# A change to a kernel

A Trainium2 kernel in Tile. Each change is traced through the code before it is run; then its result is given, and at the end why.

## The inputs

From the reference program:

~~~python
D_MODEL = 1024
BATCH = 1
SEQ = 1024
DEPTH = 2
DEC_BATCH = 1
DEC_SEQ = 64
PAST_LEN = 256
CHUNK = 64
N_MIXERS = 2
N_POOL = (DEPTH + 1) // 2
N_HGRN = DEPTH // 2
POOL_WINDOWS = (2, 4, 8, 16)
POOL_GROUPS = len(POOL_WINDOWS)
POOL_GW = D_MODEL // POOL_GROUPS
POOL_CACHE = min(max(POOL_WINDOWS) - 1, PAST_LEN)
HG_HEAD_DIM = 128
HG_HEADS = D_MODEL // HG_HEAD_DIM
D_FF = 2816
CONV_W = 3
EPS = 1e-6
kernel_name = 'pool_hgrn2_convffn_stream_step'
F32 = jnp.float32
_drawn_inputs = setup_inputs
def setup_inputs(seed: int = 0) -> dict:
    key = jax.random.key(seed)
    ks = jax.random.split(key, 18)
    n = jax.random.normal
    D, F = D_MODEL, D_FF
    return {
        'x_prompt': n(ks[0], (BATCH, SEQ, D), F32),
        'x_sample': n(ks[1], (DEC_BATCH, DEC_SEQ, D), F32),
        'state_pool': n(ks[2], (N_POOL, DEC_BATCH, POOL_CACHE, D), F32),
        'state_hgrn': 0.5 * n(ks[3], (N_HGRN, DEC_BATCH, HG_HEADS, HG_HEAD_DIM, HG_HEAD_DIM), F32),
        'state_ffn_conv': n(ks[4], (DEPTH, DEC_BATCH, CONV_W - 1, F), F32),
        'norm_mix_g': 1.0 + 0.02 * n(ks[5], (DEPTH, D), F32),
        'pool_w': n(ks[6], (N_POOL, POOL_GROUPS, POOL_GW, POOL_GW), F32) * POOL_GW ** -0.5,
        'pool_scale': 1.0 + 0.1 * n(ks[7], (N_POOL, D), F32),
        'hgrn_w_in': n(ks[8], (N_HGRN, D, 4 * D), F32) * D ** -0.5,
        'hgrn_lb_logits': 0.1 * n(ks[9], (DEPTH, D), F32),
        'hgrn_norm_g': 1.0 + 0.02 * n(ks[10], (N_HGRN, D), F32),
        'hgrn_w_out': n(ks[11], (N_HGRN, D, D), F32) * D ** -0.5,
        'norm_ffn_g': 1.0 + 0.02 * n(ks[12], (DEPTH, D), F32),
        'ffn_w_up': n(ks[13], (DEPTH, D, 2 * F), F32) * D ** -0.5,
        'ffn_conv_w': n(ks[14], (DEPTH, CONV_W, F), F32) * CONV_W ** -0.5,
        'ffn_conv_b': 0.01 * n(ks[15], (DEPTH, F), F32),
        'ffn_w_down': n(ks[16], (DEPTH, F, D), F32) * F ** -0.5,
        'norm_out_g': 1.0 + 0.02 * n(ks[17], (D,), F32),
    }
def setup_inputs(seed=0):
    import zlib
    import numpy as np
    out = dict(_drawn_inputs(seed))
    spreads = {}
    factors = {'hgrn_norm_g': 7.268, 'ffn_conv_b': 8.0, 'norm_out_g': 2.871}
    for name, (base, spread) in spreads.items():
        noise = np.random.default_rng([zlib.crc32(name.encode()), seed]).standard_normal(out[name].shape)
        drawn = base * np.exp(spread * noise) if base else spread * noise
        out[name] = __import__('jax').numpy.asarray(drawn.astype(out[name].dtype))
    for name, factor in factors.items():
        out[name] = (out[name] * factor).astype(out[name].dtype)
    return out
~~~

## The kernel

This version passes the check below. Parts that the changes do not touch are left out, as marked.

~~~python
from contextlib import ExitStack
import numpy as np
import concourse.bass as bass
import concourse.tile as tile
from concourse import mybir
from concourse._compat import with_exitstack
F32 = mybir.dt.float32
F32R = mybir.dt.float32r
I32 = mybir.dt.int32
U8 = mybir.dt.uint8
AF = mybir.ActivationFunctionType
ALU = mybir.AluOpType
AX = mybir.AxisListType
P = 128
D = 1024
ND = 8
NF = 22
H = 8
# ... lines 19 to 31 stand in the diff
NS = 64
CH = [(0, 384, 0), (384, 384, 0), (768, 256, 64)]
# ... lines 34 to 40 stand in the diff
PG_CW = 72
PG_CB = PG_CW + 2 * 3 * NF
PG_HIST = PG_CB + 2 * NF
PG_N = PG_HIST + 2 * 2 * NF
@with_exitstack
def trunk_kernel(ctx: ExitStack, tc: tile.TileContext, xtok, xs_tok, hist_tok, xf, par, gmix, pw, winm, ident_in,
                 masks_in, w_up, w_dn, w_in, w_out, s0, y_out, npool, nhg, nconv):
    nc = tc.nc
    PSUM = bass.MemoryType.PSUM
# ... lines 50 to 58 stand in the diff
    sp = sp_ctx.enter_context(tc.tile_pool(name="sp", bufs=1))
    pA = ctx.enter_context(tc.tile_pool(name="pA", bufs=3, space=PSUM))
    pB = ctx.enter_context(tc.tile_pool(name="pB", bufs=5, space=PSUM))
    def bankA(nm):
        return pA.tile([P, 512], F32, name=nm, tag="A")
    def bankB(nm):
# ... lines 65 to 124 stand in the diff
            self.make, self.prio, self.deps, self.tail = make, prio, list(deps), tail
            self.gen, self.ready, self.done, self.value = None, 0.0, None, None
            tasks.append(self)
        def when(self):
            t = self.ready
            for d, lag in self.deps:
                if d.done is None:
                    return None
                t = max(t, d.done + lag)
            return t
    def fill(t):
        n = int(t / 0.22)
        if n > 0:
            ps = bankB("fill")
# ... lines 139 to 145 stand in the diff
                if w is None:
                    continue
                if w <= now and (best is None or t.prio < best.prio):
                    best = t
                if soon is None or w < soon[0]:
                    soon = (w, t)
            if best is None:
                fill(min(soon[0] - now, now_max - now))
                now, best = soon
# ... lines 155 to 163 left out
    def mmc(n, passes=1):
        return passes * (n / 2.4 + 2.5) / 1e3
# ... lines 166 to 170 left out
    nc.scalar.activation(act0, act0, AF.Exp)
    prm = cons.tile([P, PG_N], F32, name="prm")
    ncv = [cons.tile([P, NF, 4], F32, name=f"ncv{l}") for l in range(2)]
# ... lines 174 to 179 stand in the diff
        return prm[:, base + i:base + i + 1]
    def rstd(ss, nb, nm):
        t = tiny.tile([P, 3, 4], F32, name=f"nt_{nm}", tag="newton")
        m, y, a = (t[:, i, :nb] for i in range(3))
        nc.vector.tensor_scalar(m, ss[0], 1.0 / ss[1], EPS, op0=ALU.mult, op1=ALU.add)
# ... lines 185 to 192 left out
        nc.vector.tensor_tensor(a, a, m, op=ALU.mult)
        nc.vector.scalar_tensor_tensor(y, a, 1.875, y, op0=ALU.add, op1=ALU.mult)
        return y
    def blocks(c):
        n = NCOL[c]
        return [(b * P, min(P, n - b * P)) for b in range((n + P - 1) // P)]
# ... lines 199 to 211 stand in the diff
            with tc.issue_after(last.ins):
                for d in range(ND):
                    nc.scalar.activation(x[c][:, d, :], x[c][:, d, :], AF.Copy, scale=col(gbase, d))
# ... lines 215 to 220 stand in the diff
            nc.tensor.transpose(pt[:w, i * P:(i + 1) * P], acc[:, o:o + w], ident)
        ss = tiny.tile([P, 4], F32, name=f"ss_{nm}", tag="ss")
        full = sum(1 for _, w in blk if w == P)
        if full < len(blk):
            nc.vector.memset(ss[:, :len(blk)], 1.0)
        nc.vector.tensor_reduce(ss[:, :full], pt[:, :full * P].rearrange("p (b f) -> p b f", f=P), axis=AX.X, op=ALU.add)
        for i, (o, w) in enumerate(blk):
            if w < P:
                nc.vector.tensor_reduce(ss[:w, i:i + 1], pt[:w, i * P:(i + 1) * P], axis=AX.X, op=ALU.add)
        r = rstd((ss[:, :len(blk)], D), len(blk), nm)
        yield 0.11 * len(blk), N_RSTD[kind]
# ... lines 232 to 239 stand in the diff
                on_pool = c < 2 or d in (2, 5)
                eng, r_ = (nc.gpsimd, rs) if on_pool else (nc.vector, pr)
                eng.tensor_tensor(x[c][:, d, :], x[c][:, d, :], r_[:, :n], op=ALU.mult)
                if c < 2 and d % 2 or c == 2 and (d % 2 == 0 or d == ND - 1):
# ... lines 244 to 254 stand in the diff
        nc.vector.tensor_tensor(lbt[:, 0], lg[:, 0], lg[:, 1], op=ALU.max)
        nc.vector.tensor_tensor(lbt[:, 1], lg[:, 0], lbt[:, 0], op=ALU.subtract)
        nc.vector.tensor_tensor(lbt[:, 2], lg[:, 1], lbt[:, 0], op=ALU.subtract)
        nc.scalar.activation(lbt[:, 1:3], lbt[:, 1:3], AF.Exp)
        nc.vector.tensor_tensor(lbt[:, 3], lbt[:, 1], lbt[:, 2], op=ALU.add)
        nc.vector.reciprocal(lbt[:, 3], lbt[:, 3])
        nc.vector.tensor_tensor(lbt[:, 1], lbt[:, 1], lbt[:, 3], op=ALU.mult)
        nc.vector.tensor_tensor(lbt[:, 2], lbt[:, 2], lbt[:, 3], op=ALU.mult)
# ... lines 263 to 269 stand in the diff
        toks.append(lst + ([(-1, NS)] if nsmp else []))
    def token_sums(c):
        lst = []
        for i, (t, w) in enumerate(toks[c]):
            if c == 1 and i < 2:
                xt = x[2].rearrange("p d n -> p (d n)")[:, i * D:(i + 1) * D]
            else:
                xt = sp.tile([P, D], F32, name=f"xt{t}", tag="xt", bufs=4)
            if t < 0:
                rows, k, var = NS, NS + 15, 2
                nc.sync.dma_start(xt[:NS], xs_tok)
                ld = nc.sync.dma_start(xt[NS:k], hist_tok)
            else:
                rows, var = (w, 1) if t == 0 else (w + 16, 0)
                k = rows
                ld = nc.sync.dma_start(xt[:rows], xtok[t + w - rows:t + w])
            lst.append((t, w, xt, rows, k, var))
        if c == 0:
# ... lines 288 to 294 stand in the diff
        for i, (t, w, xt, rows, k, var) in enumerate(lst):
            junk = hn_lo[c].rearrange("p d n -> p (d n)")[:, (i % 2) * D:(i % 2 + 1) * D]
            if c == 0 and i % 2:
                nc.vector.tensor_tensor_reduce(junk[:rows], xt[:rows], xt[:rows], 1.0, 0.0, ALU.mult, ALU.add, ss[:rows, i:i + 1])
            else:
                nc.scalar.activation(junk[:rows], xt[:rows], AF.Square, accum_out=ss[:rows, i:i + 1])
        if c == 0:
            nc.sync.dma_start(x[c], xf[c])
        else:
# ... lines 304 to 310 stand in the diff
            with tc.issue_after(ld.ins):
                load_ready()
        return lst, ss
        yield
    def pool_diffs(c, lst, ss):
        n, npmt = NCOL[c], CH[c][1]
        r = rstd((ss[:, :len(lst)], D), len(lst), f"p{c}")
        wr = []
        for i, (t, w, xt, rows, k, var) in enumerate(lst):
            if t < 0:
                continue
            wt = sp.tile([P, 4 * TW], F32, name=f"wr{t}", tag="wr", bufs=4)
            if i % 2:
                nc.scalar.activation(wt[:rows], wm[var][:rows], AF.Copy, scale=r[:rows, i:i + 1])
            else:
# ... lines 326 to 332 stand in the diff
                    nc.vector.scalar_tensor_tensor(xt[:rows], xt[:rows], r[:rows, i:i + 1], gB[:rows], op0=ALU.mult, op1=ALU.mult)
                    nc.scalar.dma_start(npool[1], xt[49:64])
                elif t == SEQ - 64:
                    nc.vector.scalar_tensor_tensor(gB[64:80], xt[64:80], r[64:80, i:i + 1], gB[64:80], op0=ALU.mult, op1=ALU.mult)
                    nc.scalar.dma_start(npool[0], gB[65:80])
        yield 0.0, L_WR[c]
        def diffs(d):
            pd = bankB(f"pd{c}_{d}")
            o = 0
            for i, (t, w, xt, rows, k, var) in enumerate(lst):
                wt = wm[var] if t < 0 else wr[i]
                nc.tensor.matmul(pd[:, o:o + w], xt[:k, d * P:(d + 1) * P], wt[:k, d // 2 * TW:d // 2 * TW + w], start=True, stop=True)
                o += w
            g = col(PG_MIX0, d)
            nc.scalar.activation(hn_hi[c][:, d, :npmt], pd[:, :npmt], AF.Copy, scale=g)
            nc.vector.scalar_tensor_tensor(hn_lo[c][:, d, :npmt], pd[:, :npmt], g, hn_hi[c][:, d, :npmt].bitcast(F32), op0=ALU.mult, op1=ALU.subtract)
            if npmt < n:
                split(hn_hi[c][:, d, npmt:], hn_lo[c][:, d, npmt:], pd[:, npmt:n], nc.vector)
        for d in range(ND):
            diffs(d)
            yield len(lst) * mmc(TW, 4), 0.0
        if c == 2:
            sp_ctx.close()
    def pool_mix(c):
# ... lines 357 to 471 stand in the diff
            nc.scalar.copy(masks[:, :, i * MW:(i + 1) * MW], mraw[:, :3 * MW].rearrange("p (l t) -> p l t", l=3))
        return
        yield
    def buf(nm, tag, bufs=2, w=NMAX):
        return gp.tile([P, w], F32, name=nm, tag=tag, bufs=bufs)
    S = {}
    def proj(h, c, stage, out, ks):
        n = NCOL[c]
# ... lines 480 to 496 stand in the diff
                nc.vector.tensor_tensor(q[:, NMAX:NMAX + n], q[:, NMAX:NMAX + n], ps[:, :n], op=ALU.mult)
                out["q"] = q
            elif k == 1:
                f = buf(f"f{h}_{c}", "f")
                kk = buf(f"k{h}_{c}", "k")
                nc.scalar.activation(f[:, :n], ps[:, :n], AF.Sigmoid)
                nc.scalar.activation(kk[:, :n], ps[:, :n], AF.Sigmoid, scale=-1.0)
                nc.scalar.activation(f[:, :n], f[:, :n], AF.Identity, bias=lbt[:, 4, h:h + 1], scale=lbt[:, 5, h:h + 1])
# ... lines 505 to 511 stand in the diff
                gt = buf(f"gt{h}_{c}", "gt")
                nc.scalar.activation(gt[:, :n], ps[:, :n], AF.Sigmoid)
                nc.vector.tensor_tensor(gt[:, :n], gt[:, :n], ps[:, :n], op=ALU.mult)
                out["gt"] = gt
            yield mmc(n, 3), 0.0
    def core(h, c, pr, stage):
# ... lines 518 to 524 left out
        nm = f"{h}_{c}"
        if smp:
            S[("s", h)] = gp.tile([P, P], F32, name=f"S0_{h}", tag="S0")
            nc.sync.dma_start(S[("s", h)], s0[h])
        def to_tokens(dst, src, nm2):
            pt = bankB(nm2)
            for i, (o, w) in enumerate(blk):
                nc.tensor.transpose(pt[:w, i * P:(i + 1) * P], src[:, o:o + w], ident)
# ... lines 533 to 545 stand in the diff
                lev = len(tl) - 1
                m = (n if lev < 6 else so) >> (lev + 1)
                o = sum(a.shape[-1] for a in tl[1:])
                two = tl[-1][:, :2 * m].rearrange("p (m two) -> p m two", two=2)
                nc.vector.tensor_tensor(tp[:, o:o + m], two[:, :, 0], two[:, :, 1], op=ALU.mult)
                tl.append(tp[:, o:o + m])
# ... lines 552 to 561 left out
        for lev in range(3):
            totals(2 * lev + 1)
            hh = 4 ** lev
# ... lines 565 to 585 left out
            for i, ps in enumerate(pls):
                r, num = blk[2 * i][1], min(2, nb - 2 * i)
                dst = at[:r, 2 * i * P:2 * i * P + num * r].rearrange("p (b m w) -> p b m w", b=num, w=4 * hh)
                src = ps[:r, :num * 3 * r // 2].rearrange("p (b e m w) -> p b e m w", b=num, e=2, w=3 * hh)
# ... lines 590 to 612 left out
        kt = slot(f"kt{nm}", "hr", 2)
# ... lines 614 to 636 left out
        stage[0] = 3
        yield nb * mmc(P, 4), LAT_STATE
# ... lines 639 to 645 stand in the diff
            if old[i] is not None:
                nc.tensor.matmul(po[:w, fs], qq[:, o:o + w], old[i], start=False, stop=True)
        for i, (o, w) in enumerate(blk):
# ... lines 649 to 655 stand in the diff
        stage[0] = 4
        yield nb * mmc(P, 8), LAT_RMS
        while "gt" not in pr:
            yield 0.0, 0.2
        gt = pr["gt"]
# ... lines 661 to 665 left out
        oh = slot(f"ogh{nm}", f"hh{c}", 2, F32R, n)
        ol = slot(f"ogl{nm}", f"hl{c}", 2, F32R, n)
        split(oh, ol, ogr[:, :n], nc.vector)
        stage[0] = 5
        yield nb * 0.109, 0.0
# ... lines 671 to 686 stand in the diff
    cores, outs, tail, stages = [], [], [], []
    for h in range(H):
        for c in range(3):
            main[0] += 1
            deps = [(start, 0.0)]
# ... lines 692 to 700 left out
            first = Task(lambda h=h, c=c, st2=st2, out=out: proj(h, c, st2, out, range(NK)), main[0], deps)
            prev = Task(lambda h=h, c=c, st2=st2, out=out: proj(h, c, st2, out, range(NK, 4)), main[0], [(first, 0.0)])
            cores.append(Task(lambda h=h, c=c, out=out, st=st: core(h, c, out, st), 100 + h * 3 + c, [(first, LAT_START)]))
            if h % 2:
                pair = [cores[-4], cores[-1]]
                deps = [(cores[-1], LAT_OG[h == H - 1])]
                if outs:
                    deps.append((outs[-1], 0.0))
# ... lines 709 to 718 stand in the diff
        for t in range(TW):
            for s in range(t - win + 1, t + 1):
                wm[s + 16, 0, g, t] += np.float32(1.0 / win)
                if s >= 0:
                    wm[s, 1, g, t] += np.float32(1.0 / min(win, t + 1))
# ... lines 724 to 777 left out
        return nc.dram_tensor(name, shape, F32, kind="ExternalOutput").ap()
# ... lines 779 to 794 left out
~~~

## The check

Each version is built for the chip and then run in the instruction-level simulator with its race detector on. The run must end, and the outputs must be finite and agree with the reference within bounds. A version can fail by a data race, a semaphore race, a deadlock, NaN or inf, wrong values, a read of memory that it has not written, or a refusal by the build. The simulator fills memory that was never written with NaN and refuses most reads of bytes that still belong to an earlier tile. Tile gives a tile its slot at its first write; tiles of one tag take their slots in the order in which the code first writes them, while other ready work may be reordered; a deadlock over slots is found when the kernel is built. The race detector takes semaphore waits and drains, with what follows from them, as order. Queue order serves between TensorE's matmuls and transposes, except in the row-tile case below; on another engine it does not order a compute instruction's write after an earlier compute instruction's read, whatever the distance. It also counts as data races, when nothing orders them, two engines on one PSUM bank and 32-partition quadrant, reads included; two matmuls from different row tiles of one tiling mode into one bank and quadrant; and two Pool instructions in which different Q7 cores both read or both write the same 16 partitions, the cores being counted from each operand's start partition. A wait on an engine's compute instruction covers its earlier compute instructions. Most reads of SBUF or PSUM bytes last written under another tensor's name are refused, padding included.

## Change 1, to the kernel above

~~~diff
--- before.py
+++ after.py
@@ -19,13 +19,14 @@
 EPS = 1e-6
 LAT_LEVEL, LAT_COPY, LAT_STATE, LAT_RMS, LAT_START, LAT_DIAG, LAT_LAST = 3.21, 1.44, 1.7, 8.95, 0.77, 1.94, 1.54
 LAT_OG = (5.59, 2.06)
-L_HID, L_PD = 6.36, 0.01
+L_HID, L_PD = 8.5, 0.01
 L_TOK, L_WR = (1.84, 7.56, 15.25), (0.5, 6.74, 6.97)
 T_FILL = 6.3
 N_SUM = (3.73, 5.0, 7.29, 3.53)
 N_RSTD = (5.22, 6.22, 6.06, 6.57)
 N_STEP = (0.6, 1.62, 1.34, 0.0)
 N_END = (-7.13, -6.74, -4.0, 0.0)
+L_MIX = (1.1, 1.1, 2.2, 4.4)
 NK = 3
 MW = 3 * P // 2
 SEQ = 1024
@@ -34,7 +35,9 @@
 NCOL = [a + b for _, a, b in CH]
 NMAX = 384
 TW = 96
-NW = 6
+HW_ = D // 2
+NR, NR_G = 8, 3
+NRAW = 6
 SLOT = NMAX + 4
 WINS = (2, 4, 8, 16)
 PG_MIX0, PG_MIX1, PG_FFN0, PG_FFN1, PG_OUT, PG_PSC, PG_GN, PG_L0, PG_L1 = (8 * i for i in range(9))
@@ -50,9 +53,8 @@
     cons = ctx.enter_context(tc.tile_pool(name="cons", bufs=1))
     xp = ctx.enter_context(tc.tile_pool(name="xp", bufs=1))
     hnp = ctx.enter_context(tc.tile_pool(name="hnp", bufs=1))
-    rawp = ctx.enter_context(tc.tile_pool(name="rawp", bufs=1))
-    wp = ctx.enter_context(tc.tile_pool(name="wp", bufs=NW))
-    tmp = ctx.enter_context(tc.tile_pool(name="tmp", bufs=2))
+    rawp = ctx.enter_context(tc.tile_pool(name="rawp", bufs=NRAW))
+    wp = ctx.enter_context(tc.tile_pool(name="wp", bufs=1))
     wk = ctx.enter_context(tc.tile_pool(name="wk", bufs=1))
     tiny = ctx.enter_context(tc.tile_pool(name="tiny", bufs=2))
     sp_ctx = ExitStack()
@@ -65,60 +67,104 @@
         return pB.tile([P, 512], F32, name=nm, tag="B")
     queue = []
     loaded = {}
-    def q_add(key, src):
-        queue.append((key, src))
-    order, dead = [], set()
+    places = {}
+    free = [(i, False) for i in range(NR)]
     def load_ready(most=None):
-        while queue and (len(order) < NW or order[-NW] in dead) and (most is None or len(order) < most):
-            key, src = queue.pop(0)
-            i = len(order)
-            order.append(key)
-            hi = wp.tile([P, D], F32R, name=f"whi{i}", tag="whi")
-            lo = wp.tile([P, D], F32R, name=f"wlo{i}", tag="wlo")
-            if i in (1, 3, 5):
-                raw = sp.tile([P, D], F32, name=f"raw{i}", tag="raw2")
-            else:
-                raw = rawp.tile([P, D], F32, name=f"raw{i}", tag="raw")
-            nc.sync.dma_start(raw, src)
-            nc.scalar.copy(hi, raw)
-            for o in range(0, D, D // 2):
-                cs = slice(o, o + D // 2)
-                nc.gpsimd.tensor_tensor(lo[:, cs], raw[:, cs], hi[:, cs].bitcast(F32), op=ALU.subtract)
+        while queue and (most is None or len(loaded) < most):
+            ph, key, make = queue[0]
+            own = [p for p in free if p[1]] if ph == "g" else []
+            p = own[0] if own else next((p for p in free if not p[1]), None)
+            if p is None:
+                return
+            free.remove(p)
+            queue.pop(0)
+            places[key] = p
+            i, extra = p
+            pool = gp if extra else wp
+            nm = "_".join(str(k) for k in key)
+            hi = pool.tile([P, HW_], F32R, name=f"whi{nm}", tag=f"whi{i}", bufs=1)
+            lo = pool.tile([P, HW_], F32R, name=f"wlo{nm}", tag=f"wlo{i}", bufs=1)
+            src = make(nm)
+            nc.scalar.copy(hi, src)
+            nc.gpsimd.tensor_tensor(lo, src, hi.bitcast(F32), op=ALU.subtract)
             loaded[key] = (hi, lo)
+    def raw_block(nm, src, i):
+        raw = rawp.tile([P, HW_], F32, name=f"raw{nm}", tag="raw")
+        nc.sync.dma_start(raw, src[:, i * HW_:(i + 1) * HW_])
+        return raw
+    def q_unit(ph, key, src, halves=(0, 1)):
+        for i in halves:
+            queue.append((ph, key + (i,), lambda nm, i=i: raw_block(nm, src, i)))
+    PARTS = {"a11": (0,), "a12": (1,), "a21": (2,), "a22": (3,), "a5": (0, 1, ALU.add), "a2": (2, 3, ALU.add),
+             "a1": (0, 3, ALU.add), "a7": (1, 3, ALU.subtract), "a6": (2, 0, ALU.subtract)}
+    def q_mix(key, gate, val, part):
+        bs = PARTS[part]
+        def make(nm):
+            t = [raw_block(f"{nm}_{b}", (gate, val)[b // 2], b % 2) for b in bs[:2]]
+            if len(t) > 1:
+                nc.vector.tensor_tensor(t[0], t[0], t[1], op=bs[2])
+            return t[0]
+        queue.append(("f", key + (part,), make))
     def drop(*keys):
-        dead.update(keys)
+        for k in keys:
+            p = places.pop(k)
+            if not p[1] or mix["g"]:
+                free.append(p)
         load_ready()
+    def both(*key):
+        return key + (0,), key + (1,)
     def get(key):
         return loaded[key]
+    def unit(key, o):
+        return loaded[key + (o // HW_,)], slice(o % HW_, o % HW_ + P)
     def need(*keys):
         while any(k not in loaded for k in keys):
             yield 0.0, 0.5
-    def mm3(ps, w, wsl, a_hi, a_lo, first, last):
-        nc.tensor.matmul(ps, w[0][:, wsl], a_hi, start=first, stop=False)
-        nc.tensor.matmul(ps, w[0][:, wsl], a_lo, start=False, stop=False)
-        nc.tensor.matmul(ps, w[1][:, wsl], a_hi, start=False, stop=last)
+    def mm3(ps, w, wsl, a_hi, a_lo, first, last, more=False):
+        nc.tensor.matmul(ps, w[0][:, wsl], a_hi, start=first, stop=False, skip_group_check=more)
+        nc.tensor.matmul(ps, w[0][:, wsl], a_lo, start=False, stop=False, skip_group_check=more)
+        nc.tensor.matmul(ps, w[1][:, wsl], a_hi, start=False, stop=last, skip_group_check=more)
     def split(hi, lo, src, lo_eng):
         nc.scalar.copy(hi, src)
         lo_eng.tensor_tensor(lo, src, hi.bitcast(F32), op=ALU.subtract)
-    def ffn_units(l, js):
-        for j in js:
-            q_add(("up", l, j), w_up[l, j])
-            q_add(("up", l, NF + j), w_up[l, NF + j])
-        for j in js:
-            q_add(("dn", l, j), w_dn[l, j])
     groups = [[2 * i, 2 * i + 1] for i in range(11)]
-    q_add(("pw", 0), pw[0])
-    q_add(("pw", 1), pw[1])
-    for g in groups:
-        ffn_units(0, g)
+    PLAIN = ("a11", "a12", "a21", "a22")
+    def ffn_units(l):
+        def mixes(j, parts, x=""):
+            for p in parts:
+                q_mix(("up" + x, l, j), w_up[l, j], w_up[l, NF + j], p)
+        def dn(js):
+            for i in range(2):
+                for j in js:
+                    q_unit("f", ("dn", l, j), w_dn[l, j], (i,))
+        for gi, (j0, j1) in enumerate(groups):
+            if gi == 0:
+                for p in ("a22", "a2", "a11", "a5", "a1"):
+                    mixes(j0, (p,))
+                    mixes(j1, (p,))
+                for j in (j0, j1):
+                    mixes(j, ("a7", "a6"))
+                for j in (j0, j1):
+                    mixes(j, PLAIN, "p")
+                continue
+            mixes(j0, PLAIN + ("a1",))
+            dn(groups[gi - 1])
+            mixes(j0, ("a5", "a2", "a7", "a6"))
+            if gi < len(groups) - 1:
+                mixes(j1, PLAIN + ("a1", "a5", "a2", "a7", "a6"))
+            else:
+                mixes(j1, ("a11", "a22", "a1", "a5", "a2", "a7", "a6", "a12", "a21"))
+        dn(groups[-1])
+    q_unit("f", ("pw", 0), pw[0])
+    q_unit("f", ("pw", 1), pw[1])
+    ffn_units(0)
     for h in range(H):
         for k in range(4):
-            q_add(("in", h, k), w_in[k, h])
+            q_unit("g", ("in", h, k), w_in[k, h])
         if h % 2:
-            q_add(("out", h - 1), w_out[h - 1])
-            q_add(("out", h), w_out[h])
-    for g in groups:
-        ffn_units(1, g)
+            q_unit("g", ("out", h - 1), w_out[h - 1])
+            q_unit("g", ("out", h), w_out[h])
+    ffn_units(1)
     tasks = []
     class Task:
         def __init__(self, make, prio, deps=(), tail=0.0):
@@ -139,7 +185,13 @@
             for _ in range(n):
                 nc.tensor.matmul(ps[:, :P], warm, warm, start=True, stop=True)
     def run(now, now_max):
+        cnt=0
         while tasks:
+            cnt+=1
+            if cnt>60000:
+                import inspect
+                msg=[(t.prio,t.done,t.gen and t.gen.gi_frame and (t.gen.gi_code.co_name,t.gen.gi_frame.f_lineno, t.gen.gi_yieldfrom and (t.gen.gi_yieldfrom.gi_code.co_name,t.gen.gi_yieldfrom.gi_frame.f_locals.get('t'),t.gen.gi_yieldfrom.gi_frame.f_lineno, t.gen.gi_yieldfrom.gi_yieldfrom and str(t.gen.gi_yieldfrom.gi_yieldfrom.gi_frame.f_locals)[:200]))) for t in tasks if t.when() is not None]
+                raise RuntimeError(str((now,msg,free,places,[q[1] for q in queue[:3]])))
             best = soon = None
             for t in tasks:
                 w = t.when()
@@ -174,6 +226,29 @@
     x = [xp.tile([P, ND, NCOL[c]], F32, name=f"x{c}") for c in range(3)]
     hn_hi = [hnp.tile([P, ND, NCOL[c]], F32R, name=f"hnhi{c}") for c in range(3)]
     hn_lo = [hnp.tile([P, ND, NCOL[c]], F32R, name=f"hnlo{c}") for c in range(3)]
+    mix = {"g": False}
+    for t, c, o in (("4", 0, 0), ("2", 0, 4), ("3", 1, 0), ("5", 1, 4)):
+        mix[t] = tuple(a[c][:, o:o + 4, :] for a in (hn_hi, hn_lo))
+    mixed = set()
+    phase_ctx = [None]
+    def phase_pool(nm):
+        if phase_ctx[0] is not None:
+            phase_ctx[0].close()
+        phase_ctx[0] = ExitStack()
+        return phase_ctx[0].enter_context(tc.tile_pool(name=nm, bufs=1, reuse_waits="tile"))
+    def open_mix(l):
+        mix["g"] = False
+        free[:] = [p for p in free if not p[1]]
+        pool = phase_pool(f"mix{l}")
+        for t in ("1", "7", "6"):
+            mix[t] = tuple(pool.tile([P, 4, NMAX], F32R, name=f"mix{l}{p}{t}") for p in ("h", "l"))
+    gp = None
+    def open_g():
+        nonlocal gp
+        gp = phase_pool("g")
+        mix["g"] = True
+        free.extend((NR + i, True) for i in range(NR_G))
+        load_ready()
     def slot(nm, tag, bufs=1, dt=F32, w=SLOT):
         return wk.tile([P, w], dt, name=nm, tag=tag, bufs=bufs)
     def col(base, i):
@@ -199,13 +274,13 @@
     def norm(c, gbase, nm, kind):
         final = kind == 3
         n = NCOL[c]
-        acc = [tmp.tile([P, NMAX], F32, name=f"acc{i}_{nm}", tag=f"acc{i}", bufs=1) for i in range(2)]
+        acc = [slot(f"acc{i}_{nm}", "ge", 3) for i in range(2)]
         for d in range(ND):
             a = acc[d % 2][:, :n]
             if d < 2:
                 nc.scalar.activation(a, x[c][:, d, :], AF.Square)
             else:
-                sq = tmp.tile([P, NMAX], F32, name=f"sq_{nm}{d}", tag="sq")
+                sq = slot(f"sq_{nm}{d}", "cv", 3)
                 last = nc.scalar.activation(sq[:, :n], x[c][:, d, :], AF.Square)
                 (nc.vector if kind == 0 or final and c == 2 or d % 2 else nc.gpsimd).tensor_tensor(a, a, sq[:, :n], op=ALU.add)
         if final:
@@ -215,6 +290,7 @@
         yield 0.0, N_SUM[kind]
         a0, acc = acc
         nc.vector.tensor_tensor(acc[:, :n], acc[:, :n], a0[:, :n], op=ALU.add)
+        acc = acc[:, :n]
         pt = bankB(f"nps_{nm}")
         blk = blocks(c)
         for i, (o, w) in enumerate(blk):
@@ -232,8 +308,11 @@
         pr = bankB(f"nr_{nm}")
         for i, (o, w) in enumerate(blk):
             nc.tensor.transpose(pr[:, o:o + w], r[:w, i:i + 1].to_broadcast([w, P]), ident[:w, :w])
+        if kind in (0, 2) and c < 2:
+            yield from mixes(c, gbase, nm, pr[:, :n], kind // 2)
+            return
         if final:
-            rs = tmp.tile([P, NMAX], F32, name=f"r_{nm}", tag="t", bufs=3)
+            rs = slot(f"r_{nm}", "cv", 3)
             nc.scalar.copy(rs[:, :n], pr[:, :n])
         for d in range(ND):
             if final:
@@ -244,11 +323,43 @@
                     d0 = d - (0 < d and (c < 2 or d % 2 == 0))
                     nc.sync.dma_start(y_out[c][:, d0:d + 1, :], x[c][:, d0:d + 1, :])
             else:
-                t = tmp.tile([P, NMAX], F32, name=f"hn_{nm}{d}", tag="t", bufs=3)
+                t = slot(f"hn_{nm}{d}", "cv", 3)
                 nc.vector.scalar_tensor_tensor(t[:, :n], x[c][:, d, :], col(gbase, d), pr[:, :n], op0=ALU.mult, op1=ALU.mult)
                 split(hn_hi[c][:, d, :], hn_lo[c][:, d, :], t[:, :n], (nc.vector, nc.gpsimd)[d % 2 or kind == 2])
                 if d < ND - 1:
                     yield 0.0, N_STEP[kind]
+    rows = {}
+    def mix_row(nm, i, d, gbase, r, tag="cv", bufs=3):
+        t = slot(nm, tag, bufs)[:, :NMAX] if tag == "cv" else slot(nm, tag, bufs, F32, NMAX)
+        nc.vector.scalar_tensor_tensor(t, x[i][:, d, :], col(gbase, d), r, op0=ALU.mult, op1=ALU.mult)
+        return t
+    def mixes(c, gbase, nm, pr, l):
+        rows["pr", c] = pr
+        for k in range(4):
+            keep = mix_row(f"keep{nm}_{k}", c, k + 4 * c, gbase, pr, (f"hh{c}", f"hl{c}")[k // 2], 2)
+            rows[c, k] = keep
+            oth = mix_row(f"oth{nm}_{k}", c, k + 4 - 4 * c, gbase, pr)
+            single, pair = ("2", "4") if c == 0 else ("5", "3")
+            split(mix[single][0][:, k, :], mix[single][1][:, k, :], keep, (nc.vector, nc.gpsimd)[k % 2])
+            nc.vector.tensor_tensor(oth, oth, keep, op=ALU.subtract)
+            split(mix[pair][0][:, k, :], mix[pair][1][:, k, :], oth, (nc.gpsimd, nc.vector)[k % 2])
+            yield 0.0, L_MIX[c]
+    def late(gbase, l):
+        open_mix(l)
+        for t in ("1", "7", "6"):
+            for k in range(4):
+                nm = f"late{l}{t}{k}"
+                if t == "1":
+                    m, oth = slot(nm, "cv", 3)[:, :NMAX], rows[0, k]
+                elif t == "7":
+                    m = oth = mix_row(nm, 0, k + 4, gbase, rows["pr", 0])
+                else:
+                    m = oth = mix_row(nm, 1, k, gbase, rows["pr", 1])
+                nc.vector.tensor_tensor(m, oth, rows[t != "6", k], op=ALU.add)
+                split(mix[t][0][:, k, :], mix[t][1][:, k, :], m, nc.gpsimd)
+            mixed.add((l, t))
+            if t != "6":
+                yield 0.0, L_MIX[2 + (t == "1")]
     lbt = cons.tile([P, 6, ND], F32, name="lbt")
     def lower_bound():
         lg = prm[:, PG_L0:PG_L0 + 16].rearrange("p (a b) -> p a b", a=2)
@@ -263,7 +374,7 @@
         nc.vector.tensor_tensor(lbt[:, 4], lbt[:, 1], lbt[:, 2], op=ALU.add)
         nc.vector.tensor_tensor(lbt[:, 4], lbt[:, 4], lbt[:, 1], op=ALU.subtract)
         nc.vector.tensor_scalar(lbt[:, 5], lbt[:, 4], -1.0, 1.0, op0=ALU.mult, op1=ALU.add)
-    wm = [slot(f"wm{i}", ("hh1", "hh1", "hl1")[i], 2, F32, 4 * TW) for i in range(3)]
+    wm = [sp.tile([P, 4 * TW], F32, name=f"wm{i}") for i in range(3)]
     toks = []
     for c, (t0, npmt, nsmp) in enumerate(CH):
         lst = [(t, min(TW, t0 + npmt - t)) for t in range(t0, t0 + npmt, TW)]
@@ -288,7 +399,7 @@
             for i in (1, 0):
                 nc.sync.dma_start(wm[i], winm[i])
             nc.sync.dma_start(ident, ident_in)
-            load_ready(1)
+            load_ready(2)
             nc.sync.dma_start(prm, par)
         ss = tiny.tile([P, 4], F32, name=f"pss{c}", tag="ss")
         nc.vector.memset(ss[:, :4], 1.0)
@@ -304,7 +415,7 @@
             with tc.issue_after(ld.ins):
                 nc.sync.dma_start(x[c], xf[c])
         if c == 0:
-            load_ready(3)
+            load_ready(6)
         if c == 1:
             lower_bound()
             nc.sync.dma_start(wm[2], winm[2])
@@ -326,7 +437,7 @@
                 nc.vector.tensor_scalar(wt[:rows], wm[var][:rows], r[:rows, i:i + 1], None, op0=ALU.mult)
             wr.append(wt)
         if c == 2:
-            gB = sp.tile([P, D], F32, name="gB", tag="raw2")
+            gB = sp.tile([P, D], F32, name="gB")
             nc.sync.dma_start(gB, gmix.to_broadcast([P, D]))
             for i, (t, w, xt, rows, k, var) in enumerate(lst):
                 if t < 0:
@@ -357,115 +468,197 @@
         n = NCOL[c]
         for e in range(ND):
             g = e // 2
-            w2 = get(("pw", g // 2))
             pe = bankB(f"pe{c}{e}")
             for kt in range(2):
                 o = (g % 2) * 512 + kt * 256 + (e % 2) * P
-                mm3(pe[:, :n], w2, slice(o, o + P), hn_hi[c][:, 2 * g + kt, :], hn_lo[c][:, 2 * g + kt, :], kt == 0, kt == 1)
+                mm3(pe[:, :n], *unit(("pw", g // 2), o), hn_hi[c][:, 2 * g + kt, :], hn_lo[c][:, 2 * g + kt, :], kt == 0, kt == 1)
             nc.vector.scalar_tensor_tensor(x[c][:, e, :], pe[:, :n], col(PG_PSC, e), x[c][:, e, :], op0=ALU.mult, op1=ALU.add)
             yield mmc(n, 6), 0.0
         if c == 2:
-            drop(("pw", 0), ("pw", 1))
+            drop(*both("pw", 0), *both("pw", 1))
     hn_ready = []
     for c in range(3):
         ts = Task(lambda c=c: token_sums(c), 10 + c, [(tk, 0.0)] if c else [])
-        tk = Task(lambda c=c, ts=ts: pool_diffs(c, *ts.value), 7 + c, [(ts, L_TOK[c])])
+        tk = Task(lambda c=c, ts=ts: pool_diffs(c, *ts.value), 7 + c, [(ts, L_TOK[c])] + ([(pm, 0.0)] if c == 2 else []))
         pm = Task(lambda c=c: pool_mix(c), 4 + c, [(tk, L_PD)])
         hn_ready.append(Task(lambda c=c: norm(c, PG_FFN0, f"f0{c}", 0), c, [(pm, 0.0)], N_END[0]))
+    late_deps = [(tk, 0.0)]
     main = [1000]
-    def ffn(l, hn_ready, also, gbase, nm, kind):
+    def ffn(l, hn_ready, late_deps, gin, gbase, nm, kind):
         carry = cons.tile([P, NF, 2], F32, name=f"carry{l}", tag="carry")
-        def up(j, jj, c, hid):
+        N0, N2 = NCOL[0], NCOL[2]
+        def conv(j, c, ge):
             n = NCOL[c]
             npmt, nsmp = CH[c][1:]
-            yield from need(("up", l, j), ("up", l, NF + j))
-            wg, wv = get(("up", l, j)), get(("up", l, NF + j))
-            pg = bankA(f"pg{l}_{j}_{c}")
-            pv = bankA(f"pv{l}_{j}_{c}")
-            for ps, w in ((pg, wg), (pv, wv)):
-                for kt in range(ND):
-                    mm3(ps[:, :n], w, slice(kt * P, kt * P + P), hn_hi[c][:, kt, :], hn_lo[c][:, kt, :], kt == 0, kt == ND - 1)
-                    if kt < ND - 1 or ps is pg:
-                        yield mmc(n, 3), 0.0
-            ge = slot(f"ge{l}_{j}_{c}", "ge", 2)
-            if c == 0:
-                nc.gpsimd.memset(ge[:, 0:2], 0.0)
-            else:
-                nc.gpsimd.tensor_copy(ge[:, 0:2], carry[:, j, :])
-            nc.scalar.copy(ge[:, 2:2 + npmt], pg[:, :npmt])
-            if not nsmp:
-                nc.gpsimd.tensor_copy(carry[:, j, :], ge[:, npmt:npmt + 2])
             wd = n
             if nsmp:
                 hb = PG_HIST + (l * NF + j) * 2
                 nc.gpsimd.tensor_copy(ge[:, npmt + 2:npmt + 4], prm[:, hb:hb + 2])
-                nc.scalar.copy(ge[:, npmt + 4:npmt + 4 + nsmp], pg[:, npmt:n])
                 wd = n + 2
                 nc.gpsimd.tensor_copy(ncv[l][:, j, 0:2], ge[:, npmt:npmt + 2])
                 nc.gpsimd.tensor_copy(ncv[l][:, j, 2:4], ge[:, npmt + 2 + nsmp:npmt + 4 + nsmp])
             cw = [PG_CW + (l * 3 + i) * NF + j for i in range(3)]
             cb = PG_CB + l * NF + j
-            t = slot(f"cv{l}_{j}_{c}", "cv", 2)
+            t = slot(f"cv{l}_{j}_{c}", "cv", 3)
             nc.scalar.activation(t[:, :wd], ge[:, 2:2 + wd], AF.Identity, bias=prm[:, cb:cb + 1], scale=prm[:, cw[2]:cw[2] + 1])
             nc.vector.scalar_tensor_tensor(t[:, :wd], ge[:, 0:wd], prm[:, cw[0]:cw[0] + 1], t[:, :wd], op0=ALU.mult, op1=ALU.add)
             nc.vector.scalar_tensor_tensor(t[:, :wd], ge[:, 1:1 + wd], prm[:, cw[1]:cw[1] + 1], t[:, :wd], op0=ALU.mult, op1=ALU.add)
             nc.scalar.activation(t[:, :wd], t[:, :wd], AF.Silu)
+            return t
+        def hidden(j, jj, c, t, val, hid):
+            n = NCOL[c]
+            npmt, nsmp = CH[c][1:]
             hr = slot(f"hr{l}_{j}_{c}", "hr", 2)
-            nc.vector.tensor_tensor(hr[:, :npmt], t[:, :npmt], pv[:, :npmt], op=ALU.mult)
+            nc.vector.tensor_tensor(hr[:, :npmt], t[:, :npmt], val[:, :npmt], op=ALU.mult)
             if nsmp:
-                nc.vector.tensor_tensor(hr[:, npmt:n], t[:, npmt + 2:n + 2], pv[:, npmt:n], op=ALU.mult)
-            hid[jj] = (slot(f"hh{l}_{j}_{c}", f"hh{c}", 2, F32R, n), slot(f"hl{l}_{j}_{c}", f"hl{c}", 2, F32R, n))
-            split(hid[jj][0], hid[jj][1], hr[:, :n], nc.vector)
-            if nsmp:
-                drop(("up", l, j), ("up", l, NF + j))
-            yield mmc(n, 3), 0.0
-        def down(js, c, hid):
-            n = NCOL[c]
-            yield from need(*[("dn", l, j) for j in js])
+                nc.vector.tensor_tensor(hr[:, npmt:n], t[:, npmt + 2:n + 2], val[:, npmt:n], op=ALU.mult)
+            hid[c][jj] = (slot(f"hh{l}_{j}_{c}", f"hh{c}", 2, F32R, n), slot(f"hl{l}_{j}_{c}", f"hl{c}", 2, F32R, n))
+            split(hid[c][jj][0], hid[c][jj][1], hr[:, :n], nc.vector)
+        def prod(ps, key, t, first=True):
+            yield from need(key)
+            while t in "176" and (l, t) not in mixed:
+                yield 0.0, 0.5
+            for k in range(4):
+                mm3(ps[:, :N0], get(key), slice(k * P, k * P + P), mix[t][0][:, k, :], mix[t][1][:, k, :], first and k == 0, k == 3, not first)
+                if k < 3:
+                    yield mmc(N0, 3), 0.0
+        def kept(nm, tag, bufs, ps):
+            m = slot(nm, tag, bufs)[:, :N0]
+            nc.scalar.copy(m, ps[:, :N0])
+            return m
+        def plain(key, j, jj, hid, rest=()):
+            pg, pv = bankA(f"pg{l}_{j}"), bankA(f"pv{l}_{j}")
+            for ps, parts in ((pg, PLAIN[:2]), (pv, PLAIN[2:])):
+                for kt in range(ND):
+                    w = key + (parts[kt // 4],)
+                    yield from need(w)
+                    mm3(ps[:, :N2], get(w), slice(kt % 4 * P, kt % 4 * P + P), hn_hi[2][:, kt, :], hn_lo[2][:, kt, :], kt == 0, kt == ND - 1)
+                    if kt % 4 == 3 and parts[kt // 4] not in rest:
+                        drop(w)
+                    if kt < ND - 1:
+                        yield mmc(N2, 3), 0.0
+                if ps is pg:
+                    npmt = CH[2][1]
+                    ge = slot(f"ge{l}_{j}_2", "ge", 3)
+                    nc.gpsimd.tensor_copy(ge[:, 0:2], carry[:, j, :])
+                    nc.scalar.copy(ge[:, 2:2 + npmt], pg[:, :npmt])
+                    nc.scalar.copy(ge[:, npmt + 4:N2 + 4], pg[:, npmt:N2])
+                    cv = conv(j, 2, ge)
+                    yield mmc(N2, 3), 0.0
+            hidden(j, jj, 2, cv, pv, hid)
+            yield mmc(N2, 3), 0.0
+        class Block:
+            def __init__(self, j, jj, hid):
+                self.j, self.jj, self.hid, self.key = j, jj, hid, ("up", l, j)
+            def part(self, t, keep=False):
+                j, jj, hid, key, nm = self.j, self.jj, self.hid, self.key, f"{l}_{self.j}"
+                w = key + ({"3": "a11", "4": "a22"}.get(t, "a" + t),)
+                if t in "345" or t == "2":
+                    bank = "x" if t in "35" else "y"
+                    chained = t in "52"
+                    if not chained:
+                        setattr(self, bank, bankA(f"p{bank}{nm}"))
+                    ps = getattr(self, bank)
+                elif t == "1":
+                    ps, chained = bankA(f"pw{nm}"), False
+                else:
+                    ps, chained = bankB(f"pz{t}{nm}"), False
+                yield from prod(ps, w, t, not chained)
+                if not keep:
+                    drop(w)
+                if t in "341":
+                    if hasattr(self, "e"):
+                        nc.vector.tensor_tensor(self.e, self.e, ps[:, :N0], op=ALU.add)
+                    else:
+                        self.e = kept(f"e{nm}", "e", 2, ps)
+                elif t == "5":
+                    self.ge1 = slot(f"ge{nm}_1", "ge", 3)
+                    nc.scalar.copy(self.ge1[:, 2:2 + N0], ps[:, :N0])
+                    nc.gpsimd.tensor_copy(carry[:, j, :], self.ge1[:, N0:N0 + 2])
+                elif t == "2":
+                    self.v0 = kept(f"v{nm}", "v", 2, ps)
+                elif t == "7":
+                    g0 = slot(f"g{nm}", "g", 1)[:, :N0]
+                    nc.gpsimd.tensor_tensor(g0, self.e, self.ge1[:, 2:2 + N0], op=ALU.subtract)
+                    ge0 = slot(f"ge{nm}_0", "ge", 3)
+                    nc.gpsimd.memset(ge0[:, 0:2], 0.0)
+                    nc.gpsimd.tensor_tensor(self.e, self.e, self.v0, op=ALU.subtract)
+                    nc.vector.tensor_tensor(ge0[:, 2:2 + N0], g0, ps[:, :N0], op=ALU.add)
+                    nc.gpsimd.tensor_copy(self.ge1[:, 0:2], ge0[:, N0:N0 + 2])
+                    hidden(j, jj, 0, conv(j, 0, ge0), self.v0, hid)
+                else:
+                    nc.vector.tensor_tensor(self.e, self.e, ps[:, :N0], op=ALU.add)
+                    hidden(j, jj, 1, conv(j, 1, self.ge1), self.e, hid)
+                yield mmc(N0, 3), 0.0
+        def parts(*steps):
+            for b, t in steps:
+                yield from b.part(t)
+        def up_a(b):
+            yield from plain(b.key, b.j, b.jj, b.hid, ("a11", "a22"))
+            yield from parts(*((b, t) for t in "341"))
+        def up_b(b, end):
+            if end:
+                yield from b.part("3", True)
+                yield from b.part("4", True)
+                yield from parts(*((b, t) for t in "15276"))
+                yield from plain(b.key, b.j, b.jj, b.hid)
+            else:
+                yield from parts(*((b, t) for t in "5276"))
+        def down(js, cs, hid):
+            yield from need(*(k for j in js for k in both("dn", l, j)))
             for d in range(ND):
-                pd = bankB(f"dn{l}_{js[0]}_{c}_{d}")
-                for jj, j in enumerate(js):
-                    mm3(pd[:, :n], get(("dn", l, j)), slice(d * P, d * P + P), hid[jj][0], hid[jj][1], jj == 0, jj == len(js) - 1)
-                nc.vector.tensor_tensor(x[c][:, d, :], x[c][:, d, :], pd[:, :n], op=ALU.add)
-                yield mmc(n, 3 * len(js)), 0.0
-            if c == 2:
-                drop(*[("dn", l, j) for j in js])
+                for c in cs:
+                    n = NCOL[c]
+                    pd = bankB(f"dn{l}_{js[0]}_{c}_{d}")
+                    for jj, j in enumerate(js):
+                        mm3(pd[:, :n], *unit(("dn", l, j), d * P), hid[c][jj][0], hid[c][jj][1], jj == 0, jj == len(js) - 1)
+                    nc.vector.tensor_tensor(x[c][:, d, :], x[c][:, d, :], pd[:, :n], op=ALU.add)
+                    if c == 2 and d % 4 == 3:
+                        drop(*(("dn", l, j, d // 4) for j in js))
+                    yield mmc(n, 3 * len(js)), 0.0
         def finish():
             nc.sync.dma_start(nconv[l], ncv[l])
             return
             yield
-        after, dn_prev, up_prev = [], [None] * 3, None
+        prev, before = None, None
+        def task(make, deps):
+            main[0] += 1
+            return Task(make, main[0], deps)
         for gi, js in enumerate(groups):
             hid = [{}, {}, {}]
-            last = gi == len(groups) - 1
-            order = [(j, c) for c in range(3) for j in js] if last or gi == 0 else [(j, c) for j in js for c in range(3)]
-            ups = [[], [], []]
-            for j, c in order:
-                deps = [(hn_ready[c], 0.0)] + (also if c else []) if gi == 0 else []
-                if dn_prev[c]:
-                    deps.append((dn_prev[c], 0.0))
-                if up_prev:
-                    deps.append((up_prev, 0.0))
-                main[0] += 1
-                up_prev = Task(lambda j=j, c=c, hid=hid, js=js: up(j, js.index(j), c, hid[c]), main[0], deps)
-                ups[c].append(up_prev)
-            for c in range(3):
-                deps = [(t, L_HID) for t in ups[c]]
-                if c:
-                    deps.append((dn_prev[c - 1], 0.0))
-                elif gi:
-                    deps.append((dn_prev[2], 0.0))
-                dn_prev[c] = Task(lambda c=c, hid=hid, js=js: down(js, c, hid[c]), 500, deps)
-                if last:
-                    after.append(Task(lambda c=c: norm(c, gbase, f"{nm}{c}", kind), c, [(dn_prev[c], 0.0)], N_END[kind]))
-        Task(lambda: finish(), 400, [(t, 0.0) for t in dn_prev])
+            b0, b1 = (Block(j, jj, hid) for jj, j in enumerate(js))
+            if gi == 0:
+                both_ = lambda ts, bs=(b0, b1): parts(*((b, t) for t in ts for b in bs))
+                mixer = Task(lambda: late(gin, l), 3, [(hn_ready[1], 0.0)] + late_deps)
+                t0 = task(lambda: both_("42"), [(hn_ready[0], 0.0)])
+                t1 = task(lambda: both_("35"), [(t0, 0.0), (hn_ready[1], 0.0)])
+                t2 = task(lambda b0=b0, b1=b1: parts((b0, "1"), (b1, "1"), (b0, "7"), (b0, "6"), (b1, "7"), (b1, "6")), [(t1, 0.0), (hn_ready[1], -N_END[kind - 1])])
+                prev = t2
+                for b in (b0, b1):
+                    prev = task(lambda b=b: plain(("upp", l, b.j), b.j, b.jj, b.hid), [(prev, 0.0), (hn_ready[2], 0.0)])
+            else:
+                a = task(lambda b=b0: up_a(b), [(prev, 0.0)])
+                Task(lambda f=before: down(*f), 500, [(prev, L_HID), (a, 0.0)])
+                prev = task(lambda b=b0: up_b(b, False), [(a, 0.0)])
+                end = gi == len(groups) - 1
+                if not end:
+                    prev = task(lambda b=b1: up_a(b), [(prev, 0.0)])
+                prev = task(lambda b=b1, end=end: up_b(b, end), [(prev, 0.0)])
+            before = js, (0, 1, 2), hid
+        after, dn = [], None
+        for c in range(3):
+            deps = [(dn, 0.0)] if dn else []
+            deps.append((prev, L_HID if c == 2 else 0.0))
+            dn = Task(lambda c=c, js=js, hid=hid: down(js, (c,), hid), 500, deps)
+            after.append(Task(lambda c=c: norm(c, gbase, f"{nm}{c}", kind), c, [(dn, 0.0)], N_END[kind]))
+        Task(finish, 400, [(dn, 0.0)])
         return after
-    hn_ready = ffn(0, hn_ready, [(tk, 0.0)], PG_MIX1, "m1", 1)
-    masks = cons.tile([P, 3, 2 * MW], U8, name="masks")
-    gp = None
+    hn_ready = ffn(0, hn_ready, late_deps, PG_FFN0, PG_MIX1, "m1", 1)
+    masks = None
     def hgrn_start():
-        nonlocal gp
-        gp = ctx.enter_context(tc.tile_pool(name="gp", bufs=1, reuse_waits="tile"))
+        nonlocal masks
+        open_g()
+        masks = gp.tile([P, 3, 2 * MW], U8, name="masks")
         mraw = buf("mraw", "q", w=2 * NMAX)
         nc.sync.dma_start(mraw[:, :3 * MW], masks_in)
         for i in range(2):
@@ -480,17 +673,16 @@
         if c == 0 and 0 in ks:
             S[h] = None
         for k in ks:
-            yield from need(("in", h, k))
+            yield from need(*both("in", h, k))
             ps = bankA(f"pj{h}_{c}_{k}")
-            w = get(("in", h, k))
             for kt in range(ND):
-                mm3(ps[:, :n], w, slice(kt * P, kt * P + P), hn_hi[c][:, kt, :], hn_lo[c][:, kt, :], kt == 0, kt == ND - 1)
+                mm3(ps[:, :n], *unit(("in", h, k), kt * P), hn_hi[c][:, kt, :], hn_lo[c][:, kt, :], kt == 0, kt == ND - 1)
                 if kt < ND - 1:
                     yield mmc(n, 3), 0.0
             while stage and stage[0] < (4, 3, 2, 5)[k]:
                 yield 0.0, 0.2
             if c == 2:
-                drop(("in", h, k))
+                drop(*both("in", h, k))
             if k == 0:
                 q = buf(f"q{h}_{c}", "q", w=2 * NMAX)
                 nc.scalar.activation(q[:, NMAX:NMAX + n], ps[:, :n], AF.Sigmoid)
@@ -505,7 +697,7 @@
                 nc.scalar.activation(kk[:, :n], kk[:, :n], AF.Copy, scale=lbt[:, 5, h:h + 1])
                 out.update(k=kk, f=f)
             elif k == 2:
-                v = slot(f"v{h}_{c}", "cv", 2)
+                v = slot(f"v{h}_{c}", "cv", 3)
                 nc.scalar.copy(v[:, :n], ps[:, :n])
                 out["v"] = v
             else:
@@ -533,13 +725,13 @@
             nc.scalar.copy(dst[:, :full * P], pt[:, :full * P])
             if smp:
                 nc.scalar.copy(dst[:NS, so:so + P], pt[:NS, so:so + P])
-        at = buf(f"at{nm}", "at")
+        at = slot(f"at{nm}", "e", 2)[:, :NMAX]
         def prod(a, b, nm2):
             ps = bankB(nm2)
             for o, w in blk:
                 nc.tensor.matmul(ps[:w, o:o + w], a[:, o:o + w], b[:, o:o + w], start=True, stop=True)
             return ps
-        tp = buf(f"tp{nm}", "tp")
+        tp = slot(f"tp{nm}", "v", 2)
         tl = [f[:, :n]]
         def totals(last):
             while len(tl) <= last:
@@ -639,7 +831,7 @@
         po = bankB(f"po{nm}")
         ss = tiny.tile([P, 4], F32, name=f"gss{nm}", tag="gss")
         nc.gpsimd.memset(ss[:, :4], 1.0)
-        junk = tmp.tile([P, NMAX], F32, name=f"gj{nm}", tag="sq")[:, :P]
+        junk = slot(f"gj{nm}", "g", 1)[:, :P]
         for i, (o, w) in enumerate(blk):
             fs = slice(i * P, (i + 1) * P)
             nc.tensor.matmul(po[:w, fs], at[:w, o:o + w], vt[:w, fs], start=True, stop=old[i] is None)
@@ -649,7 +841,7 @@
             fs = slice(i * P, (i + 1) * P)
             nc.scalar.activation(junk[:w], po[:w, fs], AF.Square, accum_out=ss[:w, i:i + 1])
         r = rstd((ss[:, :nb], P), nb, f"g{nm}")
-        os_ = slot(f"os{nm}", "ge", 2)
+        os_ = slot(f"os{nm}", "ge", 3)
         for i, (o, w) in enumerate(blk):
             fs = slice(i * P, (i + 1) * P)
             nc.scalar.activation(os_[:w, fs], po[:w, fs], AF.Copy, scale=r[:w, i:i + 1])
@@ -671,16 +863,15 @@
         return oh, ol
     def outp(h, c, ogs):
         n = NCOL[c]
-        yield from need(("out", h), ("out", h + 1))
-        w = [get(("out", h)), get(("out", h + 1))]
+        yield from need(*both("out", h), *both("out", h + 1))
         for d in range(ND):
             ps = bankB(f"op{h}_{c}_{d}")
             for i in range(2):
-                mm3(ps[:, :n], w[i], slice(d * P, d * P + P), ogs[i][0], ogs[i][1], i == 0, i == 1)
+                mm3(ps[:, :n], *unit(("out", h + i), d * P), ogs[i][0], ogs[i][1], i == 0, i == 1)
             nc.vector.tensor_tensor(x[c][:, d, :], x[c][:, d, :], ps[:, :n], op=ALU.add)
             yield mmc(n, 6), 0.0
         if c == 2:
-            drop(("out", h), ("out", h + 1))
+            drop(*both("out", h), *both("out", h + 1))
     main[0] += 1
     start = Task(hgrn_start, 0, [(hn_ready[0], -N_END[1])])
     prev = None
@@ -709,10 +900,11 @@
                 outs.append(Task(lambda h=h, c=c, pair=pair: outp(h - 1, c, [t.value for t in pair]), 300 + h * 3 + c, deps))
             if h == H - 1:
                 tail.append(Task(lambda c=c: norm(c, PG_FFN1, f"f1{c}", 2), c, [(outs[-1], 0.0)], N_END[2]))
-    ffn(1, tail, [], PG_OUT, "o", 3)
+    ffn(1, tail, [(outs[-1], 0.0)], PG_FFN1, PG_OUT, "o", 3)
     with tc.manual_schedule(engines={mybir.EngineType.PE}):
         fill(T_FILL)
         run(T_FILL + 4.0, 130.0)
+        phase_ctx[0].close()
 def _window_matrices():
     wm = np.zeros((P, 3, 4, TW), np.float32)
     for g, win in enumerate(WINS):
~~~

### Trace

1. Diff hunks, in order.
- Constants: L_HID 8.5, L_MIX; NW goes, and HW_=512, NR=8, NR_G=3, NRAW=6 come.
- Pools: rawp has 6 buffers, wp has per-place tags `whi{i}`/`wlo{i}`, tmp is gone.
- Queue: weights are loaded as 512-column halves or sums of halves, with `places`/`free`/`drop`.
- mm3 gains skip_group_check; ffn_units is reordered; run gains a counter.
- `mix` views on hn_hi/hn_lo of c=0,1, and phase pools for mix and gp.
- norm: acc moves to "ge", sq/t/rs to "cv"; `mixes` and `late` are new.
- wm and gB become sp tiles of their own.
- ffn: `conv`, `hidden`, `prod`, `plain`, `Block`, `up_a`, `up_b`, and new task dependencies.
- hgrn: masks in gp; at, tp and junk in tags e, v, g; proj and outp address halves.

2. Is the seven-product algebra right? Raw blocks are a11, a12 (gate, kt 0-3 and 4-7) and a21, a22 (value). With b11, b21 the low and high rows of c=0 and b12, b22 those of c=1, `mixes` gives "2"=b11, "4"=b21-b11, "5"=b22, "3"=b12-b22. `late` gives "1"=b11+b22, "7"=b21+b22, "6"=b12+b11. PARTS gives a5=a11+a12, a2=a21+a22, a1=a11+a22, a7=a12-a22, a6=a21-a11. In Block, bank x holds M3+M5 (gate of c=1) and y holds M4+M2 (value of c=0). Then e=M1+M3+M4; e-ge1+M7 is the gate of c=0, and e-v0+M6 the value of c=1. All four are Strassen's results.

3. Do the chained PSUM groups add correctly? Part "3" starts x with start=True on k=0; part "5" passes first=False, so every matmul has start=False. The Trainium skill's PSUM page says such a matmul adds where the bit is set, and each live tile has its own bank, so nothing clears it between. Tile orders the read for e before the chained write. Banks of tag A: x, y and pw are three, and in `up_a` pg and pv are freed before them by copies and the product. This closes.

4. Are the new operands legal? GpSimd in part "7" reads self.e, ge1 and v0, all SBUF slots; `ps` is read by Vector (`ge0[:, 2:2 + N0], g0, ps`). The GpSimd halves of split in `mixes` and `late` read keep, oth or m in SBUF. Vector operations have one PSUM input each. This closes.

5. Can the weight queue stall? In group 1, j0 queues a11, a12, a21, a22, a1, then four dn halves, then a5, a2, a7, a6. Eight places take the first five and three dn. `plain` with rest=("a11","a22") drops a12 and a21; parts 3, 4 and 1 drop the others. Then dn plus a5, a2, a7, a6 fill eight. In the last group, j1 keeps a11 and a22 through parts 3 and 4 and `plain` drops them. Key "upp" in group 0 matches `mixes(j, PLAIN, "p")`. No stall found here.

6. Do the keep rows in hh0/hl0 outlive their slots? Four rows fill two slots of each tag, and `hidden` for c=0 in part 7 writes hh0 next. Its first write must wait for the last reader, `late` "6", which needs no result of that write. The slot wait therefore ends. The mix pool opens after `tk` of c=2, which closes sp, so those lifetimes do not overlap.

7. Space: with mix open the known sums are x 34,816, hn 69,632, raw 12,288, w 32,768, wk 37,584 and mix 36,864, or 223,952 bytes. The old xp, hnp, rawp, wp, tmp, wk and sp sums gave 221,792 bytes. masks (576) leaves cons, so the new sum is about 1.6 KB above that old sum, and other cons lines are left out. Against 224 KiB = 229,376 bytes, at most 5,424 remain for them, before the DMA scratch is taken off; the visible cons tiles are a few KB. The sum does not show an overflow, and it cannot be closed exactly.

8. Who writes `carry` before each read? The tile is `cons.tile([P, NF, 2])` per layer, with no memset. The only writer is part "5": `nc.gpsimd.tensor_copy(carry[:, j, :], self.ge1[:, N0:N0 + 2])`. The only reader is `plain`: `nc.gpsimd.tensor_copy(ge[:, 0:2], carry[:, j, :])`. Each column pair j has its own entry.
- Group 0, j=0,1: t1 runs "35", t2 follows, and then `plain("upp")`. The write precedes the read.
- Group 1, j=2: the task `up_a(b0)` is `plain(...)` followed by parts "3", "4", "1". Part "5" is in `up_b`, `parts(*((b, t) for t in "5276"))`, a task that depends on `(a, 0.0)`. The read of carry[:, 2, :] is therefore emitted before its only write.
- Group 1, j=3: up_a then up_b again, with the same inversion. Group 10, j=20 has it too; j=21 takes the `end` branch, where part 5 comes before `plain`.

9. Could another line fill carry[:, 2, :] earlier, or could Tile move the later write ahead? The old `up` wrote carry in c=0 and c=1 before c=2 read it, and that code is removed. `conv`, `hidden` and `late` do not write carry. Tile keeps dependences in the order in which the code is traced, so the later write becomes a write after the read. The gate of c=1 needs M5, which is not computed until up_b, so no value could exist at that time.

10. What do those bytes hold? In layer 0 carry has not been written at j=2, and cons is a persistent pool. The simulator's fill there is NaN. The copy would carry it into ge[:, 0:2], then into cv through the taps `ge[:, 0:wd]` and `ge[:, 1:1 + wd]`, through Silu into hr and the down product.

11. Remaining places: the run counter acts only past 60,000 turns; wm in sp is used only before sp closes; open_g follows the last up of layer 0. No earlier fault appears in these.

12. Forecast: the algebra, PSUM chaining and queue hold as far as the printed lines show. The fault that is certain on every schedule is `plain` reading carry[:, j, :] in up_a before part "5" of the same j writes it, from j=2 on. It should be met in group 1 of layer 0 as a read of never-written memory, with NaN as its visible effect if the read itself is let through.

Verdict before the run: it reads memory that it has not written, or goes out of bounds (chance of passing: 4 in 100).

### Result

The version read memory that it had not written, or went out of bounds.

~~~text
RuntimeError: Attempt to read data for sbuf tensor carry0_107 (id: 25) accessed memory that's uninitialized
~~~

## Trying a fix

Step 8 found this fault: `carry0_107` in the message is layer 0's `carry`, read by `plain` in `up_a` before part "5" writes that column. Part "5" must come before `plain`, and `a5` must load ahead of the four `dn` halves, or the places stall.

~~~diff
--- before.py
+++ after.py
@@ -148,9 +148,9 @@
                     mixes(j, PLAIN, "p")
                 continue
-            mixes(j0, PLAIN + ("a1",))
+            mixes(j0, ("a11", "a22", "a1", "a5", "a12", "a21"))
             dn(groups[gi - 1])
-            mixes(j0, ("a5", "a2", "a7", "a6"))
+            mixes(j0, ("a2", "a7", "a6"))
             if gi < len(groups) - 1:
-                mixes(j1, PLAIN + ("a1", "a5", "a2", "a7", "a6"))
+                mixes(j1, ("a11", "a22", "a1", "a5", "a12", "a21", "a2", "a7", "a6"))
             else:
                 mixes(j1, ("a11", "a22", "a1", "a5", "a2", "a7", "a6", "a12", "a21"))
@@ -595,6 +595,8 @@
                 yield from b.part(t)
         def up_a(b):
-            yield from plain(b.key, b.j, b.jj, b.hid, ("a11", "a22"))
-            yield from parts(*((b, t) for t in "341"))
+            yield from b.part("3", True)
+            yield from b.part("4", True)
+            yield from parts(*((b, t) for t in "15"))
+            yield from plain(b.key, b.j, b.jj, b.hid)
         def up_b(b, end):
             if end:
@@ -604,5 +606,5 @@
                 yield from plain(b.key, b.j, b.jj, b.hid)
             else:
-                yield from parts(*((b, t) for t in "5276"))
+                yield from parts(*((b, t) for t in "276"))
         def down(js, cs, hid):
             yield from need(*(k for j in js for k in both("dn", l, j)))
~~~

Every block now writes its `carry` column before `plain` reads it. Six mixes and two `dn` halves fill the eight places; dropping `a1` and `a5` admits the other two halves, and `plain` frees four more. Bank y stays open beside `pg` and `pv`, which makes exactly three of tag A. The `ge` tag keeps three uses a block. Slot order and later phases, which the first error hid, are the remaining risk. Chance of passing: 62 in 100.

The patched version passed the check.

The pass confirms that each `carry` column is written before its read and that the new order builds with its places, banks and slots; the patched version was not run on a chip. The patch cures the fault. It gives up `plain` running first in `up_a`, and with it the early release of a12 and a21. The reordering of j1's queue was not tested alone. No call now passes the `rest` parameter of `plain`; no further printed place shows the slip.

## Why change 1 failed

Tile orders conflicting accesses to a tile as the code emits them, so a read gets only what was emitted before it, and nothing but part "5" fills `carry`. The old kernel had the same read in `up`, protected by the `up_prev` chain, which emitted c = 0 and c = 1 before c = 2.

A chip (not run) would be harmed: the convolution at the first two prompt columns of c = 2 would use leftover bytes, in layer 1 plausibly layer 0's carry, since both layers share that slot.

The trace in hindsight. The forecast was right. Steps 8 and 9 decided it; step 10 followed the NaN onward, but the message shows that the read itself was refused first. Step 7 has a false figure: masks is 3 x 384 U8 elements, 1,152 bytes and not 576, so its sums leave the new one about 1.0 KB above the old one, not 1.6 KB. The space sums recount to 223,952 and 221,792 bytes; step 7 could not close because cons lines are left out, but the failing version reached the simulator, so the build settled the space doubt and found no slot deadlock. Its run did not settle the Strassen sums and the PSUM chaining; the patched version keeps those formulas and chained banks, and its outputs agreed with the reference.

To carry over. When a change reorders work across tasks, check for each value carried from one column chunk to the next that the part writing it is emitted before the part reading it, for a middle loop trip as well as the first and last.
